# A change to a kernel

A Trainium2 kernel in raw Bass. Each change is traced through the code before it is run; then its result is given, and at the end why.

## The inputs

From the reference program:

~~~python
D_MODEL = 1024
BATCH = 1
SEQ = 256
DEPTH = 2
N_MIXERS = 2
SB_HEADS = 16
SB_HEAD_DIM = D_MODEL // SB_HEADS
Q_BLOCK = 128
RET_HEADS = 8
RET_QK_DIM = D_MODEL // RET_HEADS
RET_V_DIM = 2 * RET_QK_DIM
RET_CHUNK = 128
ROPE_BASE = 10000.0
N_EXPERTS = 16
N_GROUPS = 4
EXPERTS_PER_GROUP = N_EXPERTS // N_GROUPS
TOP_K = 2
D_EXPERT = D_MODEL // 2
N_SB = (DEPTH + 1) // 2
N_RET = DEPTH // 2
DEEPNORM_ALPHA = (2 * DEPTH) ** 0.25
DEEPNORM_BETA = (8 * DEPTH) ** -0.25
LN_EPS = 1e-5
DEPTH_2 = 1
SSM_WIDTH = D_MODEL // 2
SSM_GROUP = 16
SSM_GROUPS = SSM_WIDTH // SSM_GROUP
SSM_STATE = 64
DT_MIN = 1e-3
DT_MAX = 1e-1
ATTN_HEADS = 8
ATTN_KV_HEADS = 2
HEAD_DIM = 64
ATTN_WIDTH = ATTN_HEADS * HEAD_DIM
IDX_HEADS = 8
IDX_DIM = 32
TOPK_MAX = 256
ROPE_THETA = 10000.0
NEG_BIG = -1e30
PEER_HEADS = 8
PEER_KEYS = 128
PEER_EXPERTS = PEER_KEYS * PEER_KEYS
PEER_KEY_DIM = 128
PEER_TOPK = 16
PEER_CHUNK = 128
NORM_EPS = 1e-6
IN_WIDTH = sum(IN_SPLITS)
_drawn_inputs = setup_inputs
def setup_inputs(seed=0):
    out = dict(first_inputs(seed))
    for name, value in second_inputs(seed + 1).items():
        if name != "x":
            out[name + "_2"] = value
    return out
def setup_inputs(seed=0):
    import zlib
    import numpy as np
    out = dict(_drawn_inputs(seed))
    spreads = {}
    factors = {'ret_gn_g': 2.8,
     'a_re_2': 200.0,
     'norm_f_g_2': 22.945,
     'a_im_2': 30.376,
     'log_dt_2': 30.824,
     'b_re_2': 37.92,
     'b_im_2': 37.152,
     'c_re_2': 35.232,
     'c_im_2': 38.168}
    for name, (base, spread) in spreads.items():
        noise = np.random.default_rng([zlib.crc32(name.encode()), seed]).standard_normal(out[name].shape)
        drawn = base * np.exp(spread * noise) if base else spread * noise
        out[name] = __import__('jax').numpy.asarray(drawn.astype(out[name].dtype))
    for name, factor in factors.items():
        out[name] = (out[name] * factor).astype(out[name].dtype)
    return out
~~~

## The kernel

This version passes the check below. Parts that the changes do not touch are left out, as marked.

~~~python
from contextlib import ExitStack
import concourse.bass as bass
import numpy as np
from concourse import mybir
from concourse.alu_op_type import AluOpType as ALU
F32 = mybir.dt.float32
I32 = mybir.dt.int32
BF16 = mybir.dt.bfloat16
F32R = mybir.dt.float32r
U32 = mybir.dt.uint32
ACT = mybir.ActivationFunctionType
AX = mybir.AxisListType
P = 128
T = 256
TT = T // P
D = 1024
# ... lines 17 to 23 stand in the diff
RMS_EPS = 1e-6
SB_HEADS = 16
SB_DIM = D // SB_HEADS
RET_HEADS = 8
RET_V = 2 * D // RET_HEADS
EXPERTS = 16
GROUPS = 4
PER_GROUP = EXPERTS // GROUPS
# ... lines 32 to 40 left out
START = {}
# ... lines 42 to 45 left out
CHUNKS = _n
# ... lines 47 to 52 left out
class Core:
    def __init__(self, nc, ctx, inputs):
        self.nc = nc
        self.ctx = ctx
        self.A = inputs
        self.fetched = 0
        self.bank = ctx.enter_context(nc.psum_tensor("bank", [P, 8, 512], F32))
        self.consts = self.sb("consts", [P, 7, P])
        self.ident = self.consts[:, 0, :]
        self.tri_neg = self.consts[:, 1, :]
        self.ones_neg = self.consts[:, 2, :]
# ... lines 64 to 70 left out
        self.landed = [nc.alloc_semaphore(f"landed{s}") for s in range(RING)]
        self.chunk_used = nc.alloc_semaphore("chunk_used")
# ... lines 73 to 75 left out
    def sb(self, name, shape, dt=F32):
        return self.ctx.enter_context(self.nc.sbuf_tensor(name, shape, dt))
# ... lines 78 to 87 left out
    def step(self, ins):
        self.n += 1
        ins.then_inc(self.sem, 1)
        return ins
    def settle(self):
        self.eng.wait_ge(self.sem, self.n)
    def do(self, ins):
        self.step(ins)
        self.settle()
def fetch_chunks(sp, K, upto):
    upto = min(upto, CHUNKS)
    for n in range(K.fetched, upto):
        if n >= RING:
            sp.wait_ge(K.chunk_used, n - RING + 1)
        size = SHORT.get(n, CHUNK)
        sp.dma_start(K.ring[:, n % RING, 0:size], K.A["stream"][n, :, 0:size]).then_inc(K.landed[n % RING], 16)
    K.fetched = max(K.fetched, upto)
def wait_chunk(pe, K, n):
    pe.wait_ge(K.landed[n % RING], 16 * (n // RING + 1))
def feature_product(pe, K, n, xT, bank0, slot=None, land=None):
    if n is not None:
        slot, land = n % RING, 16 * (n // RING + 1)
# ... lines 110 to 116 left out
def token_product(pe, K, n, xT, banks, cols=COLS, kt=KD, start=True, stop=True):
    wait_chunk(pe, K, n)
    w = K.ring[:, n % RING, 0:kt * cols].rearrange("p (k c) -> p k c", k=kt)
    for tt in range(TT):
# ... lines 121 to 124 left out
def load_stage(K, scope):
    nc = K.nc
    K.ring = scope.enter_context(nc.sbuf_tensor("ring", [P, RING, CHUNK], F32))
    K.silu_c = scope.enter_context(nc.sbuf_tensor("silu_c", [P, KD], F32))
    K.c_wide = scope.enter_context(nc.sbuf_tensor("c_wide", [P, KD, P], F32))
# ... lines 130 to 132 left out
        def _(sp):
            sp.dma_start(K.silu_c[:], K.A["c_cols"]).then_inc(c_in, 16)
            fetch_chunks(sp, K, RING)
        @block.scalar
        def _(act):
            act.dma_start(K.consts[:], K.A["consts"]).then_inc(K.loaded, 16)
            act.dma_start(K.x[:], K.A["x_tokens"]).then_inc(K.loaded, 16)
            act.wait_ge(c_in, 16)
            act.activation(K.silu_c[:], K.silu_c[:], ACT.Silu).then_inc(act_done, 1)
        @block.vector
        def _(dve):
            dve.wait_ge(act_done, 1)
            dve.tensor_copy(K.c_wide[:], K.silu_c[:].unsqueeze(2).to_broadcast([P, KD, P])).then_inc(wide_done, 1)
            dve.wait_ge(wide_done, 1)
class AdaLN:
    def __init__(self, K, name):
        self.K, self.name, self.row = K, name, ADA_ROW[name]
        self.bias_in, self.h_ready, self.turned, self.evac = (
            K.sem(f"{name}_{s}") for s in ("bias_in", "h", "turned", "evac"))
# ... lines 152 to 157 left out
        K, n0 = self.K, START[self.name]
# ... lines 159 to 169 left out
        K, n0 = self.K, START[self.name]
# ... lines 171 to 176 left out
        for tt in range(TT):
# ... lines 178 to 185 left out
        def _(sp):
            fetch_chunks(sp, K, next_start(name) + RING)
        @block.scalar
        def _(act):
            ada.bias(act, slice(0, 3 * D))
            evacuate_turned(act, K, ada.turned, ada.evac)
        @block.tensor
        def _(pe):
            ada.tensor(pe)
        @block.vector
        def _(dve):
            ada.vector(dve, Chain(dve, K.sem(f"{name}_dve")), 1)
    ada.h_scope.close()
def turn_tokens(pe, K, h, h_ready, turned):
    for tt in range(TT):
# ... lines 201 to 210 left out
def layer_norm_stage(K, name, row, project, following=None):
# ... lines 212 to 216 left out
        sb = lambda n, s: stage.enter_context(nc.sbuf_tensor(f"{name}_{n}", s, F32))
# ... lines 218 to 222 left out
        def _(sp):
            sp.dma_start(g_row[:], K.A["ln_g"][row:row + 1, :].to_broadcast([P, D])).then_inc(rows_in, 16)
            sp.dma_start(b_row[:], K.A["ln_b"][row:row + 1, :].to_broadcast([P, D])).then_inc(rows_in, 16)
            if ada:
                fetch_chunks(sp, K, next_start(following) + RING)
        @block.tensor
        def _(pe):
            if project is not None:
                project(pe)
            if ada:
                ada.tensor(pe, y_read)
# ... lines 234 to 272 left out
def stick_breaking_stage(K):
    nc = K.nc
    n0 = START["sb_in"]
    W = T + P
    act_done, dve_done, q_zeroed, zeroed = (K.sem(f"sb_{s}") for s in ("act_done", "dve_done", "q_zeroed", "v_zeroed"))
    with ExitStack() as stage:
        sb = lambda n, s: stage.enter_context(nc.sbuf_tensor(f"sb_{n}", s, F32))
        oT = sb("oT", [P, KD, T])
        heads = stage.enter_context(ExitStack())
        sb = lambda n, s: heads.enter_context(nc.sbuf_tensor(f"sb_{n}", s, F32))
# ... lines 283 to 285 left out
        with nc.Block() as block:
            @block.sync
            def _(sp):
                fetch_chunks(sp, K, START["sb_out"] + RING)
            @block.gpsimd
            def _(pool):
                pool.memset(vz[:], 0.0).then_inc(zeroed, 1)
# ... lines 293 to 303 left out
            def empty(eng, i, done):
# ... lines 305 to 309 left out
                for j in range(6):
# ... lines 311 to 318 left out
                    for half in range(2):
                        lo = half * SB_DIM
# ... lines 321 to 330 left out
            def _(act):
                empty(act, 0, act_done)
            @block.vector
            def _(dve):
                dve.memset(qz[:], 0.0).then_inc(q_zeroed, 1)
                empty(dve, 1, dve_done)
# ... lines 337 to 432 left out
def moe_stage(K, layer, ada, following=None):
    nc = K.nc
    h = ada.h
    name = f"moe{layer}"
    n0, n_end = START[name], next_start(name)
    s_ = lambda s: K.sem(f"{name}_{s}")
    small_in, logits_made, exp_ready, exp_made, group_ready, ranks_made, weights_ready, flag_ready = (
        s_(s) for s in ("small_in", "logits", "exp_ready", "exp_made", "group", "ranks", "weights", "flag"))
    silu_done, prod_done, hidden_done, chain, spread, copied = (
# ... lines 442 to 455 stand in the diff
        pairs = sb("pairs", [P, TT * GROUPS, 6])
        col = sb("col", [P, 9, TT])
        grp = sb("grp", [P, 4, TT, GROUPS])
        group = sb("group", [P, TT, GROUPS])
        rank_in = sb("rank_in", [P, TT, GROUPS])
        order = sb("order", [P, GROUPS])
        flag = sb("flag", [P, 1], I32)
        top = sb("top", [P, TT, 8])
        top_i = sb("top_i", [P, TT, 8], U32)
        top_f = sb("top_f", [P, TT, 8])
        pick = sb("pick", [P, 2, EXPERTS])
        comb = sb("comb", [P, TT, P])
# ... lines 468 to 474 stand in the diff
                                   router_b[:].unsqueeze(1).to_broadcast([P, TT, EXPERTS]), ALU.add))
            c.do(dve.tensor_reduce(col[:, 0, :], lg[:], AX.X, ALU.max))
            dve.tensor_tensor(pr[:], lg[:], bc(col[:, 0, :], EXPERTS), ALU.subtract).then_inc(exp_ready, 1)
            dve.wait_ge(exp_made, 1)
            c.do(dve.tensor_reduce(col[:, 1, :], ex[:], AX.X, ALU.add))
# ... lines 480 to 491 left out
            dve.tensor_tensor(group[:], grp[:, 2, :, :], bc(col[:, 3, :], GROUPS), ALU.is_equal).then_inc(group_ready, 1)
# ... lines 493 to 520 left out
        def combine(dve, c):
            for tt in range(TT):
                for m in range(2):
                    c.step(dve.tensor_scalar(pick[:, m, :], K.iota[:, 0:EXPERTS], top_f[:, tt, m:m + 1],
                                             col[:, 6 + m, tt:tt + 1], ALU.is_equal, ALU.mult))
# ... lines 526 to 674 stand in the diff
            def down(slot, land, e_parity, start, stop):
                pe.wait_ge(K.landed[slot], land)
                w = K.ring[:, slot, :].rearrange("p (k c) -> p k c", k=4)
                for tt in range(TT):
                    for k in range(4):
                        for dh in range(2):
# ... lines 681 to 683 left out
                last.then_inc(K.chunk_used, 1)
            pe.wait_ge(weights_ready, 1)
            for tt in range(TT):
                last = pe.transpose(K.bank[:, 1, tt * P:(tt + 1) * P], comb[:, tt, :], K.ident)
            last.then_inc(made, 1)
            pe.wait_ge(wide_ready, 1)
            for n in range(EXPERTS // 2):
                if n >= 4:
                    pe.wait_ge(copied, n - 3)
# ... lines 693 to 696 left out
            pe.wait_ge(silu_done, 2)
            feature_product(pe, K, n0 + 2, K.hT, 4)
            pe.wait_ge(prod_done, 2)
            feature_product(pe, K, n0 + 3, K.hT, 6)
            pe.wait_ge(hidden_done, 1)
            pe.wait_ge(copied, 8)
            down((n0 + 4) % RING, 16 * ((n0 + 4) // RING + 1), 0, True, False)
            with pe.Fori(0, LOOPS) as i:
# ... lines 705 to 711 stand in the diff
                    feature_product(pe, K, None, K.hT, 6, slot[1], land[1])
                    pe.wait_ge(hidden_done, 2 * i + (2 + r))
                    down(slot[2], land[2], 1 - r, False, False)
            pe.wait_ge(hidden_done, EXPERTS)
            down((n_end - 1) % RING, 16 * ((n_end - 1) // RING + 1), 1, False, True)
        def scalar_dense(act):
            def silu_gate(e, gate_chunks):
                act.wait_ge(K.chunk_used, gate_chunks)
                for j in range(2):
                    if not (isinstance(e, int) and e == 0):
                        act.wait_ge(prod_done, 2 * e - 1 + j)
                    act.activation(gated[:, j, :], K.bank[:, 4 + j, :], ACT.Silu).then_inc(silu_done, 1)
            for n in range(EXPERTS // 2):
                act.wait_ge(spread, n + 1)
                act.activation(w_all[:, 2 * n:2 * n + 2, :], K.bank[:, n % 4, :].rearrange("p (e t) -> p e t", e=2),
                               ACT.Copy, scale=-1.0).then_inc(copied, 1)
# ... lines 728 to 732 left out
        def vector_dense(dve, c):
            def make_hidden(e, parity, up_chunks):
# ... lines 735 to 745 left out
                dve.tensor_tensor(hid[:, parity, :, :], prod[:], w.unsqueeze(1).to_broadcast([P, 4, T]),
                                  ALU.mult).then_inc(hidden_done, 1)
            combine(dve, c)
            dve.wait_ge(made, 1)
            dve.tensor_tensor(diag[:], K.bank[:, 1, 0:T].unsqueeze(1).to_broadcast([P, EXPERTS, T]),
                              K.ident[:, 0:EXPERTS].unsqueeze(2).to_broadcast([P, EXPERTS, T]),
                              ALU.mult).then_inc(wide_ready, 1)
# ... lines 753 to 757 left out
        with nc.Block() as block:
            @block.sync
            def _(sp):
                sp.dma_start(router[:], K.A["router_w"]).then_inc(small_in, 16)
                sp.dma_start(router_b[:], K.A["router_b"].to_broadcast([P, EXPERTS])).then_inc(small_in, 16)
                LOOPS = (n_end - n0 - RING) // RING
                assert K.fetched == n0 + RING and (n_end - n0) % RING == 0
# ... lines 765 to 772 stand in the diff
            def _(pe):
                pe.wait_ge(small_in, 32)
                for tt in range(TT):
                    for k in range(KD):
                        last = pe.matmul(K.bank[:, 0, tt * EXPERTS:(tt + 1) * EXPERTS], K.hT[:, k, tt * P:(tt + 1) * P],
# ... lines 778 to 784 left out
                pe.matmul(K.bank[:, 3, 0:GROUPS], K.ones_neg, group[:, 1, :], start=False, stop=True).then_inc(ranks_made, 1)
# ... lines 786 to 822 left out
def retention_stage(K):
    nc = K.nc
    n0 = START["ret_in"]
    s_ = lambda s: K.sem(f"ret_{s}")
# ... lines 827 to 829 left out
    var_ready, std_ready, out_ready, turned, oT_ready, gate_ready = (
        s_(s) for s in ("var", "std", "out", "turned", "oT", "gate"))
    with ExitStack() as stage:
        sb = lambda n, s, dt=F32: stage.enter_context(nc.sbuf_tensor(f"ret_{n}", s, dt))
        qkT = sb("qkT", [P, 2 * KD, T])
        heads = stage.enter_context(ExitStack())
        sb = lambda n, s, dt=F32: heads.enter_context(nc.sbuf_tensor(f"ret_{n}", s, dt))
# ... lines 837 to 845 left out
        with nc.Block() as block:
# ... lines 847 to 849 left out
            def _(sp):
                sp.dma_start(pos, K.A["positions"].to_broadcast([P, T])).then_inc(pos_in, 16)
                sp.dma_start(freq[:], K.A["inv_freq"]).then_inc(pos_in, 16)
                sp.dma_start(decay[:], K.A["decay"]).then_inc(small_in, 16)
                sp.dma_start(o[:, 1, :], K.A["ret_gn_g"].to_broadcast([P, 2 * D])).then_inc(gn_in, 16)
                fetch_chunks(sp, K, START["ret_out"] + RING)
# ... lines 856 to 874 left out
            def source(j, i):
# ... lines 876 to 892 left out
            def _(dve):
# ... lines 894 to 907 left out
                for j in range(12):
# ... lines 909 to 916 left out
                    else:
                        dve.wait_ge(act_done, j + 1)
                        dve.wait_ge(gn_in, 16)
                        cols = slice((j - 8) * 512, (j - 7) * 512)
# ... lines 921 to 949 left out
            def _(act):
                for h in range(RET_HEADS):
                    act.wait_ge(o_made, h + 1)
                    act.activation(o[:, :, h * RET_V:(h + 1) * RET_V], obank(h).rearrange("p (t e) -> p t e", t=TT),
                                   ACT.Copy).then_inc(o_copied, 1)
                act.wait_ge(var_ready, 1)
                act.activation(std[:], mv[:, :, :, 1], ACT.Sqrt, bias=eps[:]).then_inc(std_ready, 1)
# ... lines 957 to 1000 left out
            def _(act):
                for b in range(0, 8, 2):
                    act.wait_ge(turned, b + 1)
                    act.activation(qkT[:, 2 * b:2 * b + 2, :], K.bank[:, b, :].rearrange("p (k t) -> p k t", k=2), ACT.Copy)
            @block.vector
            def _(dve):
                for b in range(1, 8, 2):
                    dve.wait_ge(turned, b + 1)
                    dve.tensor_copy(qkT[:, 2 * b:2 * b + 2, :], K.bank[:, b, :].rearrange("p (k t) -> p k t", k=2))
# ... lines 1010 to 1016 left out
def rms_norm_turn_stage(K, name, gain, before=None, keep=None, out=None):
    nc = K.nc
    row_in, chain, ss_ready, std_ready, h_ready, turned, evac = (
        K.sem(f"{name}_{s}") for s in ("row_in", "dve", "ss", "std", "h", "turned", "evac"))
    with ExitStack() as stage, nc.Block() as block:
        sb = lambda n, s: stage.enter_context(nc.sbuf_tensor(f"{name}_{n}", s, F32))
# ... lines 1023 to 1025 left out
        def _(sp):
            sp.dma_start(g_row[:], K.A[gain].to_broadcast([P, D])).then_inc(row_in, 16)
            if out is not None:
                sp.wait_ge(h_ready, TT)
                sp.dma_start(out, h[:]).then_inc(K.stored, 16)
                sp.wait_ge(K.stored, 16)
# ... lines 1032 to 1042 left out
            def _(pe):
                turn_tokens(pe, K, h, h_ready, turned)
# ... lines 1045 to 1060 left out
def projection_and_s5_stage(K, S):
    nc = K.nc
    n0 = START["in2"]
    act_done, dve_done, swapped, rotated, rope_in, zeroed, chain, gates_done, pool_chain = (
        K.sem(f"in2_{s}") for s in ("act_done", "dve_done", "swapped", "rotated", "rope_in", "zeroed", "dve", "gates", "pool"))
    s_ = lambda s: K.sem(f"s5_{s}")
    small_in, trig_ready, trig_done, b_ready, turned, b_copied = (
        s_(s) for s in ("small_in", "trig_ready", "trig_done", "b_ready", "turned", "b_copied"))
    bu_made, w_used, s_ready, y_made, y_taken, tab_ready, tab_done = (
        s_(s) for s in ("bu_made", "w_used", "s_ready", "y_made", "y_taken", "tab_ready", "tab_done"))
    NT = S5_TILES
    with ExitStack() as stage, nc.Block() as block:
# ... lines 1073 to 1075 left out
        sb = lambda n, s: stage.enter_context(nc.sbuf_tensor(f"s5_{n}", s, F32))
# ... lines 1077 to 1267 left out
        def take(dve, c, n):
            dve.wait_ge(y_made, 4 * n + 4)
            dve.scalar_tensor_tensor(y[:, n, :], S.uT[:, n, :], d_skip[:, n:n + 1], K.bank[:, 4 + n % 2, 0:T],
                                     ALU.mult, ALU.add).then_inc(y_taken, 1)
        def s5_vector_start(dve, c):
            C = lambda i: col[:, i, :]
# ... lines 1274 to 1350 left out
        def _(pe):
            project_tensor(pe)
            s5_tensor(pe)
        @block.scalar
        def _(act):
            s5_scalar_start(act)
            project_scalar(act)
            s5_scalar(act)
        @block.vector
        def _(dve):
            c = Chain(dve, chain)
            s5_vector_start(dve, c)
            project_vector(dve, c)
            s5_vector(dve, c)
SEL = 64
TAKEN = -3e38
def sparse_attention_stage(K, S):
    nc = K.nc
    s_ = lambda s: K.sem(f"dsa_{s}")
    idx_made, relu_done, score_ready, score_masked, pick_ready, pick_masked, chain = (
        s_(s) for s in ("idx_made", "relu", "score", "score_masked", "pick", "pick_masked", "dve"))
    l_made, l_used, max_ready, exp_done, p_ready, turned, pT_ready, o_made, o_copied = (
        s_(s) for s in ("l_made", "l_used", "max", "exp", "p", "turned", "pT", "o_made", "o_copied"))
    with ExitStack() as stage, nc.Block() as block:
        sb = lambda n, s, dt=F32: stage.enter_context(nc.sbuf_tensor(f"dsa_{n}", s, dt))
# ... lines 1376 to 1471 left out
        def _(dve):
# ... lines 1473 to 1523 left out
            def take(n):
                tt, j = units[n]
                dve.wait_ge(o_made, n + 1)
                dve.tensor_copy(S.yaT[:, j, tt * P:(tt + 1) * P], K.bank[:, 4 + n % 2, 0:P]).then_inc(o_copied, 1)
# ... lines 1528 to 1534 left out
def join_stage(K, S):
    nc = K.nc
    s_ = lambda s: K.sem(f"join_{s}")
    gelu_done, sig_done, y_ready, chain, m_ready, turned, evac = (
        s_(s) for s in ("gelu", "sig", "y", "dve", "m", "turned", "evac"))
    with ExitStack() as stage, nc.Block() as block:
# ... lines 1541 to 1543 left out
        def _(sp):
            fetch_chunks(sp, K, next_start("w_out2") + RING)
        @block.scalar
        def _(act):
            act.activation(S.yT[:], S.yT[:], ACT.Gelu_apprx_tanh).then_inc(gelu_done, 1)
            act.wait_ge(K.chunk_used, n_glu + 1)
            act.activation(sig[:], K.bank[:, 0:2, :].rearrange("p b (c t) -> p (b c) t", c=2), ACT.Sigmoid).then_inc(sig_done, 1)
            evacuate_turned(act, K, turned, evac)
# ... lines 1552 to 1576 left out
        def _(dve):
# ... lines 1578 to 1581 left out
            product = lambda b: K.bank[:, b:b + 4, :].rearrange("p (t b) c -> p t (b c)", t=TT)
# ... lines 1583 to 1594 left out
        sb = lambda n, s: scope.enter_context(nc.sbuf_tensor(n, s, F32))
# ... lines 1596 to 1605 left out
PK_HEADS = 8
PK = 128
TOP = 16
U_SLOTS = 4
V_SLOTS = 3
def peer_query_stage(K, scores):
    nc = K.nc
    n_wq, n_keys = START["peer_wq"], START["peer_keys"]
    act_done, dve_done, s_made = (K.sem(f"peerq_{s}") for s in ("act_done", "dve_done", "s_made"))
    with ExitStack() as stage, nc.Block() as block:
        qT = stage.enter_context(nc.sbuf_tensor("peer_qT", [P, 2 * PK_HEADS, T], F32))
        @block.tensor
        def _(pe):
            for j in range(4):
                feature_product(pe, K, n_wq + j, K.hT, 2 * j)
            wait_chunk(pe, K, n_keys)
            keys = K.ring[:, n_keys % RING, 0:2048].rearrange("p (m n) -> p m n", n=PK)
            for n in range(8):
                tt, g = n // 4, n % 4
                for done in (act_done, dve_done):
                    done_to = max(g, n // 2) + 1
                    pe.wait_ge(done, done_to)
# ... lines 1628 to 1634 left out
        def _(act):
            for j in range(4):
                act.wait_ge(K.chunk_used, n_wq + j + 1)
                act.activation(qT[:, 4 * j:4 * j + 2, :], tiles(2 * j), ACT.Copy).then_inc(act_done, 1)
            for n in range(0, 8, 2):
                act.wait_ge(s_made, n + 1)
                act.activation(scores[:, n // 4, n % 4 * 512:(n % 4 + 1) * 512], K.bank[:, n, :], ACT.Copy)
        @block.vector
        def _(dve):
            for j in range(4):
                dve.wait_ge(K.chunk_used, n_wq + j + 1)
                dve.tensor_copy(qT[:, 4 * j + 2:4 * j + 4, :], tiles(2 * j + 1)).then_inc(dve_done, 1)
            for n in range(1, 8, 2):
                dve.wait_ge(s_made, n + 1)
                dve.tensor_copy(scores[:, n // 4, n % 4 * 512:(n % 4 + 1) * 512], K.bank[:, n, :])
# ... lines 1650 to 1655 left out
def peer_stage(K, scores, scores_scope):
    nc = K.nc
    s_ = lambda s: K.sem(f"peer_{s}")
# ... lines 1659 to 1661 left out
        s_(s) for s in ("u_used", "gelu", "dve", "sel", "exp_ready", "exp_done"))
    with ExitStack() as stage:
# ... lines 1664 to 1666 left out
        sb = lambda n, s, dt=F32: route.enter_context(nc.sbuf_tensor(f"peer_{n}", s, dt))
# ... lines 1668 to 1676 left out
        hot = sb("hot", [P, TOP, TOP])
        col = sb("col", [P, 2, PK_HEADS])
        with nc.Block() as block:
            @block.sync
            def _(sp):
                for i in range(U_SLOTS):
                    sp.dma_start(u[:, i, :, :], K.A["peer_u"][i]).then_inc(u_in[i], 16)
                with sp.Fori(0, PK // U_SLOTS - 1) as g:
                    for i in range(U_SLOTS):
                        sp.wait_ge(u_used, g * U_SLOTS + (i + 1))
                        sp.dma_start(u[:, i, :, :], K.A["peer_u"][g * U_SLOTS + (U_SLOTS + i)]).then_inc(u_in[i], 16)
# ... lines 1688 to 1715 left out
            def _(dve):
                c = Chain(dve, chain)
                wide = lambda a: a.unsqueeze(2).to_broadcast([P, PK_HEADS, TOP])
# ... lines 1719 to 1754 left out
        sb = lambda n, s, dt=F32: hots.enter_context(nc.sbuf_tensor(f"peer_{n}", s, dt))
        selT = sb("selT", [P, 2, T])
        QT = 4
# ... lines 1758 to 1761 left out
        turned, selT_done, hot_ready, g_made, g_used = (s_(s) for s in ("turned", "selT", "hot", "g_made", "g_used"))
        neg_ready, away_made, b_ready = (s_(s) for s in ("neg", "away", "b_ready"))
        with nc.Block() as block:
            @block.sync
            def _(sp):
                for i in range(V_SLOTS):
                    sp.dma_start(v[:, i, :], K.A["peer_v"][i]).then_inc(v_in[i], 16)
# ... lines 1769 to 1784 left out
            def _(act):
# ... lines 1786 to 1788 left out
                def one_hot(b, first, count, used=None):
                    for q in range(QT):
                        at = bass.ds(first + q, 1) if used is not None else slice(first + q, first + q + 1)
# ... lines 1792 to 1832 left out
        BUFS = 3
        hi_ready, lo_ready, used = (s_(s) for s in ("hi", "lo", "used"))
        split = lambda n, shape: stage.enter_context(nc.sbuf_tensor(f"peer_{n}", [P, BUFS] + shape, F32R))
# ... lines 1836 to 1875 left out
            def _(act):
                def high(n, i, land):
                    act.wait_ge(v_in[i], land)
                    act.wait_ge(used, n + 1)
                    act.activation(h_hi[:, i % BUFS, :], h_tile(n), ACT.Copy)
                    act.activation(v_hi[:, i % BUFS, :], v[:, i, :], ACT.Copy).then_inc(hi_ready, 1)
                tiles(act, high)
            @block.vector
            def _(dve):
                def low(n, i, land):
                    dve.wait_ge(v_in[i], land)
                    dve.wait_ge(hi_ready, n + 1)
                    b = i % BUFS
                    dve.tensor_tensor(h_lo[:, b, :], h_tile(n), h_hi[:, b, :].bitcast(F32), ALU.subtract)
                    dve.tensor_tensor(v_lo[:, b, :], v[:, i, :], v_hi[:, b, :].bitcast(F32), ALU.subtract).then_inc(lo_ready, 1)
# ... lines 1891 to 1893 left out
        K = Core(nc, ctx, inputs)
# ... lines 1895 to 1917 left out
    rows, cols = w.shape
# ... lines 1919 to 1922 left out
    rows, cols = w.shape
# ... lines 1924 to 1950 left out
    before = np.exp((n + 1.0 + P - 1.0 - m) * lg)
# ... lines 1952 to 1959 left out
    stream = []
# ... lines 1961 to 1973 left out
    stream = np.concatenate(stream)
# ... lines 1975 to 2025 left out
~~~

## The check

Each version is built for the chip and then run in the instruction-level simulator with its race detector on. The run must end, and the outputs must be finite and agree with the reference within bounds. A version can fail by a data race, a semaphore race, a deadlock, NaN or inf, wrong values, a read of memory that it has not written, or a refusal by the build. The simulator fills memory that was never written with NaN and refuses most reads of bytes that still belong to an earlier tile. The race detector takes semaphore waits and drains, with what follows from them, as order. Queue order serves between TensorE's matmuls and transposes, except in the row-tile case below; on another engine it does not order a compute instruction's write after an earlier compute instruction's read, whatever the distance. It also counts as data races, when nothing orders them, two engines on one PSUM bank and 32-partition quadrant, reads included; two matmuls from different row tiles of one tiling mode into one bank and quadrant; and two Pool instructions in which different Q7 cores both read or both write the same 16 partitions, the cores being counted from each operand's start partition. A wait on an engine's compute instruction covers its earlier compute instructions. Most reads of SBUF or PSUM bytes last written under another tensor's name are refused, padding included.

## Change 1, to the kernel above

~~~diff
--- before.py
+++ after.py
@@ -17,7 +17,7 @@
 KD = D // P
 CHUNK = 4096
 COLS = CHUNK // KD
-RING = 6
+RING = 3
 DEPTH = 2
 ALPHA = float((2 * DEPTH) ** 0.25)
 LN_EPS = 1e-5
@@ -442,14 +442,18 @@
         s_(s) for s in ("silu", "prod", "hidden", "dve", "spread", "copied"))
     with ExitStack() as stage:
         sb = lambda n, s, dt=F32: stage.enter_context(nc.sbuf_tensor(f"{name}_{n}", s, dt))
-        tokens = sb("tokens", [P, EXPERTS * T])
-        wide = sb("wide", [P, EXPERTS * T])
-        weights = sb("slot_w", [P, EXPERTS, P])
-        hid = sb("hid", [P, 2, 4, T])
+        w_room = sb("w_room", [P, EXPERTS * T])
+        room = sb("room", [P, EXPERTS * T])
         hot = sb("hot", [P, TT, GROUPS, P])
         hotT = sb("hotT", [P, GROUPS, T])
         eq = sb("eq", [P, TT, P])
-        zero = sb("zero", [P, COLS], BF16)
+        gated_s, hidden_s = sb("gated_s", [P, COLS]), sb("hidden_s", [P, COLS])
+        slot_w = sb("slot_w", [P, EXPERTS])
+        Q = 4
+        split = lambda n, shape: stage.enter_context(nc.sbuf_tensor(f"{name}_{n}", [P] + shape, F32R))
+        w_hi, w_lo = split("w_hi", [Q, CHUNK // Q]), split("w_lo", [Q, CHUNK // Q])
+        slots_hi, slots_lo = split("slots_hi", [KD * P]), split("slots_lo", [KD * P])
+        hid_hi, hid_lo = split("hid_hi", [4 * P]), split("hid_lo", [4 * P])
         router = sb("router", [P, KD, EXPERTS])
         router_b = sb("router_b", [P, EXPERTS])
         lg, pr, ex = (sb(n, [P, TT, EXPERTS]) for n in ("lg", "pr", "ex"))
@@ -468,7 +472,6 @@
         def route(dve, c):
             bc = lambda a, n: a.unsqueeze(2).to_broadcast([P, TT, n])
             c.step(dve.memset(comb[:], 0.0))
-            c.step(dve.memset(zero[:], 0.0))
             c.step(dve.tensor_scalar(order[:], K.iota[:, 0:GROUPS], -1.0, float(GROUPS), ALU.mult, ALU.add))
             dve.wait_ge(logits_made, 1)
             c.do(dve.tensor_tensor(lg[:], K.bank[:, 0, 0:TT * EXPERTS].rearrange("p (t e) -> p t e", t=TT),
@@ -526,149 +529,210 @@
                 c.settle()
                 c.do(dve.tensor_tensor(comb[:, tt, 0:EXPERTS], pick[:, 0, :], pick[:, 1, :], ALU.add))
             dve.sem_inc(weights_ready, 1)
-        made, scattered, hot_ready, wide_ready, taken = (s_(s) for s in ("made", "scattered", "hot_ready", "wide", "taken"))
-        slots = tokens[:].rearrange("p (k g s) -> p k g s", k=KD, g=GROUPS)
-        slot_comb = wide[:].rearrange("p (t e s) -> p t e s", t=TT, e=EXPERTS)
-        y_g, hotT_g = wide[:, 0:D], wide[:, D:D + T]
-        gated_s, prod_s = hid[:, 1, 0:2, :].rearrange("p a b -> p (a b)"), hid[:, 1, 2:4, :].rearrange("p a b -> p (a b)")
-        hid_s = hid[:, 0, :, :].rearrange("p (a b) (c s) -> p a (b c) s", a=2, s=P)
-        FIRST = 14
-        def place(i, r, m):
-            c = n0 + max(3 * r - 1, 0) + m if i is None else n0 + 3 * (PER_GROUP + r) - 1 + m
-            land = 16 * (c // RING + 1)
-            return c % RING, land if i is None else 3 * PER_GROUP // RING * 16 * i + land
-        def expert(i, r):
+        made, spread_w, hot_ready, wide_ready, gathered, slots_h, slots_l = (
+            s_(s) for s in ("made", "spread_w", "hot_ready", "wide", "gathered", "slots_h", "slots_l"))
+        hi_done, lo_done, q_used, turned, hid_h, hid_l, taken = (
+            s_(s) for s in ("hi", "lo", "q_used", "turned", "hid_h", "hid_l", "taken"))
+        y_all = w_room[:].rearrange("p (g d) -> p g d", g=GROUPS)
+        LAST_DOWN = n_end - 1 - n0
+        def number(i, r):
             return r if i is None else PER_GROUP * i + (PER_GROUP + r)
+        def chunk(i, r, m):
+            if i is None:
+                return max(3 * r - 1, 0) + m, 0
+            return 3 * (PER_GROUP + r) - 1 + m, 3 * PER_GROUP * i
         def tensor_gathered(pe):
-            pe.sem_inc(scattered, 1)
+            pe.sem_inc(q_used, Q)
             pe.wait_ge(hot_ready, TT)
+            def gather(i):
+                for k in range(KD):
+                    for tt in range(TT):
+                        if i is None:
+                            one = hot[:, tt, 0, :]
+                        else:
+                            one = hot[:, tt, bass.ds(i + 1, 1), :].rearrange("p o s -> p (o s)")
+                        last = pe.matmul(K.bank[:, 2 + k // 4, k % 4 * P:(k % 4 + 1) * P], h[:, tt, k * P:(k + 1) * P],
+                                         one, start=(tt == 0), stop=(tt == 1))
+                last.then_inc(gathered, 1)
+            gather(None)
             for g in range(GROUPS):
                 for tt in range(TT):
-                    last = pe.transpose(K.bank[:, g // 2, (g % 2) * T + tt * P:(g % 2) * T + (tt + 1) * P],
+                    last = pe.transpose(K.bank[:, 4 + g // 2, (g % 2) * T + tt * P:(g % 2) * T + (tt + 1) * P],
                                         hot[:, tt, g, :], K.ident)
-                if g % 2:
-                    last.then_inc(made, 1)
-            for k in range(KD):
-                if k >= 6:
-                    pe.wait_ge(copied, k - 5)
+            last.then_inc(made, 1)
+            pe.wait_ge(weights_ready, 1)
+            for g in range(GROUPS):
+                mine = slice(g * PER_GROUP, (g + 1) * PER_GROUP)
                 for tt in range(TT):
-                    last = pe.matmul(K.bank[:, (2 + k) % 8, :], h[:, tt, k * P:(k + 1) * P],
-                                     hot[:, tt, :, :].rearrange("p g s -> p (g s)"), start=(tt == 0), stop=(tt == 1))
-                last.then_inc(made, 1)
-            for n in range(4):
-                pe.wait_ge(copied, 3 + n)
-                for tt in range(TT):
-                    pe.wait_ge(wide_ready, tt + 1)
-                    last = pe.matmul(K.bank[:, 2 + n, :], K.ones_neg, slot_comb[:, tt, 4 * n:4 * n + 4, :],
-                                     start=(tt == 0), stop=(tt == 1))
-                last.then_inc(made, 1)
-            pe.wait_ge(copied, FIRST)
-            for b in range(4):
-                pe.matmul(K.bank[:, b, :], zero[:, 0:P], zero[:], start=True, stop=False)
+                    last = pe.matmul(K.bank[:, 6, mine], hot[:, tt, g, :], comb[:, tt, mine], start=(tt == 0), stop=(tt == 1))
+            last.then_inc(spread_w, 1)
+            def quarters(c, product):
+                for q in range(Q):
+                    pe.wait_ge(lo_done, Q * c[1] + (Q * c[0] + q + 1))
+                    product(q, w_hi[:, q, :], w_lo[:, q, :]).then_inc(q_used, 1)
             def up_product(i, r, m):
-                slot, land = place(i, r, m)
-                pe.wait_ge(K.landed[slot], land)
-                w = K.ring[:, slot, :].rearrange("p (k c) -> p k c", k=KD)
-                for c in range(4):
-                    for k in range(KD):
-                        x = slots[:, k, 0, :] if i is None else slots[:, k, bass.ds(i + 1, 1), :].rearrange("p o s -> p (o s)")
-                        last = pe.matmul(K.bank[:, 4 + m, c * P:(c + 1) * P], w[:, k, c * P:(c + 1) * P], x,
-                                         start=(k == 0), stop=(k == KD - 1))
-                last.then_inc(K.chunk_used, 1)
-            def down_product(slot, land, r):
-                pe.wait_ge(K.landed[slot], land)
-                w = K.ring[:, slot, :].rearrange("p (k c) -> p k c", k=4)
+                def product(q, high, low):
+                    for k in (2 * q, 2 * q + 1):
+                        x_high, x_low = slots_hi[:, k * P:(k + 1) * P], slots_lo[:, k * P:(k + 1) * P]
+                        cols = slice(k % 2 * COLS, (k % 2 + 1) * COLS)
+                        pe.matmul(K.bank[:, m, :], x_high, high[:, cols], start=(k == 0), stop=False)
+                        pe.matmul(K.bank[:, m, :], x_high, low[:, cols], start=False, stop=False)
+                        last = pe.matmul(K.bank[:, m, :], x_low, high[:, cols], start=False, stop=(k == KD - 1))
+                    return last
+                quarters(chunk(i, r, m), product)
+            def turn_hidden(e):
+                pe.wait_ge(hidden_done, e)
                 for k in range(4):
-                    for dh in range(2):
-                        last = pe.matmul(K.bank[:, 6 + dh, :], hid_s[:, r % 2, k, :], w[:, k, dh * 512:(dh + 1) * 512],
-                                         start=(r == 0 and k == 0), stop=(r == PER_GROUP - 1 and k == 3))
-                last.then_inc(K.chunk_used, 1)
-            def scatter(count, stop):
-                pe.wait_ge(taken, count)
-                for tt in range(TT):
-                    for dh in range(2):
-                        last = pe.matmul(K.bank[:, 2 * tt + dh, :], hotT_g[:, tt * P:(tt + 1) * P],
-                                         y_g[:, dh * 512:(dh + 1) * 512], start=False, stop=stop)
-                last.then_inc(scattered, 1)
+                    last = pe.transpose(K.bank[:, 4, k * P:(k + 1) * P], hidden_s[:, k * P:(k + 1) * P], K.ident)
+                last.then_inc(turned, 1)
+            def down_product(c, e, r):
+                def product(q, high, low):
+                    x_high, x_low = hid_hi[:, q * P:(q + 1) * P], hid_lo[:, q * P:(q + 1) * P]
+                    for x, w, first, final in ((x_high, high, True, False), (x_high, low, False, False), (x_low, high, False, True)):
+                        for dh in range(2):
+                            last = pe.matmul(K.bank[:, 6 + dh, :], x, w[:, dh * 512:(dh + 1) * 512],
+                                             start=(first and r == 0 and q == 0),
+                                             stop=(final and r == PER_GROUP - 1 and q == Q - 1))
+                    return last
+                pe.wait_ge(hid_l, e)
+                quarters(c, product)
             def experts(i):
                 for r in range(PER_GROUP):
-                    first = i is None and r == 0
-                    e = expert(i, r)
-                    if not first:
+                    e = number(i, r)
+                    if r == 0 and i is not None:
+                        gather(i)
+                        down_product(chunk(i, -1, 2), PER_GROUP * i + (PER_GROUP - 1), 2)
+                    if r == 0:
+                        pe.wait_ge(slots_l, 1 if i is None else i + 2)
+                    if i is not None or r:
                         pe.wait_ge(silu_done, e)
                     up_product(i, r, 0)
-                    if not first:
-                        pe.wait_ge(prod_done, e)
+                    if i is not None or r:
+                        turn_hidden(e)
                     up_product(i, r, 1)
-                    if i is not None and r == 1:
-                        scatter(i + 1, False)
-                    if not first:
-                        pe.wait_ge(hidden_done, e)
-                        down_product(*place(i, r, 2), (r - 1) % PER_GROUP)
+                    if r < PER_GROUP - 1 and (i is not None or r):
+                        if r == 1 and i is not None:
+                            pe.wait_ge(taken, i + 1)
+                        down_product(chunk(i, r, 2), e, (r - 1) % PER_GROUP)
             experts(None)
             with pe.Fori(0, GROUPS - 1) as i:
                 experts(i)
-            pe.wait_ge(hidden_done, EXPERTS)
-            down_product((n_end - 1) % RING, 16 * ((n_end - 1) // RING + 1), PER_GROUP - 1)
-            scatter(GROUPS, True)
+            down_product((LAST_DOWN - 1, 0), EXPERTS - 1, PER_GROUP - 2)
+            turn_hidden(EXPERTS)
+            down_product((LAST_DOWN, 0), EXPERTS, PER_GROUP - 1)
+            pe.wait_ge(taken, GROUPS)
+            for tt in range(TT):
+                for dh in range(2):
+                    for g in range(GROUPS):
+                        pe.matmul(K.bank[:, 2 * tt + dh, :], hotT[:, g, tt * P:(tt + 1) * P],
+                                  y_all[:, g, dh * 512:(dh + 1) * 512], start=(g == 0), stop=(g == GROUPS - 1))
         def scalar_gathered(act):
-            outs = [hotT[:, 0:2, :], hotT[:, 2:4, :]] + [slots[:, k, :, :] for k in range(KD)]
-            for n, out in enumerate(outs):
-                act.wait_ge(made, n + 1)
-                act.activation(out, K.bank[:, n % 8, :].rearrange("p (a b) -> p a b", a=out.shape[1]), ACT.Copy).then_inc(copied, 1)
-            for n in range(4):
-                act.wait_ge(made, len(outs) + n + 1)
-                act.activation(weights[:, 4 * n:4 * n + 4, :], K.bank[:, 2 + n, :].rearrange("p (e s) -> p e s", e=4),
-                               ACT.Copy, scale=-1.0).then_inc(copied, 1)
-            def take(g, used):
-                act.wait_ge(K.chunk_used, used)
-                act.wait_ge(scattered, g + 1)
-                source = hotT[:, g, :] if isinstance(g, int) else hotT[:, bass.ds(g, 1), :].rearrange("p o t -> p (o t)")
-                act.activation(hotT_g, source, ACT.Copy)
-                act.activation(y_g, K.bank[:, 6:8, :].rearrange("p b c -> p (b c)"), ACT.Copy).then_inc(taken, 1)
+            def high(c, after=None):
+                at = n0 + c[0]
+                for q in range(Q):
+                    if q == 0:
+                        act.wait_ge(K.landed[at % RING], 16 * (at // RING + 1) if isinstance(c[1], int) else
+                                    16 * (3 * PER_GROUP // RING) * c[2] + 16 * (at // RING + 1))
+                    act.wait_ge(q_used, Q * c[1] + (Q * c[0] + q + 1))
+                    act.activation(w_hi[:, q, :], K.ring[:, at % RING, q * CHUNK // Q:(q + 1) * CHUNK // Q],
+                                   ACT.Copy).then_inc(hi_done, 1)
+                    if after and q in after:
+                        after[q]()
+            def of(i, r, m):
+                return chunk(i, r, m) + (i,)
+            def slots_high(i):
+                act.wait_ge(gathered, 1 if i is None else i + 2)
+                act.activation(slots_hi[:], K.bank[:, 2:4, :].rearrange("p b c -> p (b c)"), ACT.Copy).then_inc(slots_h, 1)
+            def hidden_high(e):
+                act.wait_ge(turned, e)
+                act.activation(hid_hi[:], K.bank[:, 4, :], ACT.Copy).then_inc(hid_h, 1)
+            def silu_gate(i, r, e):
+                c = chunk(i, r, 0)
+                act.wait_ge(q_used, Q * c[1] + (Q * c[0] + 2 * Q))
+                if i is not None or r:
+                    act.wait_ge(hidden_done, e)
+                act.activation(gated_s[:], K.bank[:, 0, :], ACT.Silu).then_inc(silu_done, 1)
+            def take(g, done):
+                act.wait_ge(q_used, done)
+                out = y_all[:, g, :] if isinstance(g, int) else y_all[:, bass.ds(g, 1), :].rearrange("p o d -> p (o d)")
+                act.activation(out, K.bank[:, 6:8, :].rearrange("p b c -> p (b c)"), ACT.Copy).then_inc(taken, 1)
+            slots_high(None)
+            act.wait_ge(made, 1)
+            act.activation(hotT[:].rearrange("p g t -> p (g t)"), K.bank[:, 4:6, :].rearrange("p b c -> p (b c)"), ACT.Copy).then_inc(copied, 1)
             def experts(i):
                 for r in range(PER_GROUP):
-                    first = i is None and r == 0
-                    e = expert(i, r)
-                    act.wait_ge(K.chunk_used, n0 + 1 if first else 3 * e + n0)
-                    if not first:
-                        act.wait_ge(prod_done, e)
-                    act.activation(gated_s, K.bank[:, 4, :], ACT.Silu).then_inc(silu_done, 1)
-                    if i is not None and r == 0:
-                        take(i, 3 * PER_GROUP * i + (n0 + 3 * PER_GROUP + 2))
+                    e = number(i, r)
+                    if r == 0 and i is not None:
+                        high(of(i, -1, 2), {1: lambda: slots_high(i)})
+                    if r == 1 and i is not None:
+                        high(of(i, r, 0), {1: lambda: take(i, Q * 3 * PER_GROUP * i + Q * (3 * PER_GROUP + 3))})
+                    else:
+                        high(of(i, r, 0))
+                    after = {2: lambda: silu_gate(i, r, e)}
+                    if i is not None or r:
+                        after[1] = lambda: hidden_high(e)
+                    high(of(i, r, 1), after)
+                    if r < PER_GROUP - 1 and (i is not None or r):
+                        high(of(i, r, 2))
             experts(None)
             with act.Fori(0, GROUPS - 1) as i:
                 experts(i)
-            take(GROUPS - 1, n_end)
-        def vector_gathered(dve, c):
+            high((LAST_DOWN - 1, 0, None))
+            high((LAST_DOWN, 0, None), {1: lambda: hidden_high(EXPERTS)})
+            take(GROUPS - 1, Q * (LAST_DOWN + 2))
+        def vector_gathered(dve, c_):
             for tt in range(TT):
                 dve.tensor_tensor(hot[:, tt, :, :], eq[:, tt, :].unsqueeze(1).to_broadcast([P, GROUPS, P]),
                                   group[:, tt, :].unsqueeze(2).to_broadcast([P, GROUPS, P]), ALU.mult).then_inc(hot_ready, 1)
-            combine(dve, c)
-            for tt in range(TT):
-                dve.tensor_tensor(slot_comb[:, tt, :, :], eq[:, tt, :].unsqueeze(1).to_broadcast([P, EXPERTS, P]),
-                                  comb[:, tt, 0:EXPERTS].unsqueeze(2).to_broadcast([P, EXPERTS, P]), ALU.mult).then_inc(wide_ready, 1)
+            combine(dve, c_)
+            def low(c, after=None):
+                at = n0 + c[0]
+                for q in range(Q):
+                    dve.wait_ge(hi_done, Q * c[1] + (Q * c[0] + q + 1))
+                    dve.tensor_tensor(w_lo[:, q, :], K.ring[:, at % RING, q * CHUNK // Q:(q + 1) * CHUNK // Q],
+                                      w_hi[:, q, :].bitcast(F32), ALU.subtract).then_inc(lo_done, 1)
+                    if after and q in after:
+                        after[q]()
+                dve.wait_ge(lo_done, Q * c[1] + (Q * c[0] + Q))
+                dve.sem_inc(K.chunk_used, 1)
+            def slots_low(i):
+                dve.wait_ge(slots_h, 1 if i is None else i + 2)
+                dve.tensor_tensor(slots_lo[:], K.bank[:, 2:4, :].rearrange("p b c -> p (b c)"), slots_hi[:].bitcast(F32),
+                                  ALU.subtract).then_inc(slots_l, 1)
+            def hidden_low(e):
+                dve.wait_ge(hid_h, e)
+                dve.tensor_tensor(hid_lo[:], K.bank[:, 4, :], hid_hi[:].bitcast(F32), ALU.subtract).then_inc(hid_l, 1)
+            def make_hidden(i, r, e, c=None):
+                c = c or chunk(i, r, 1)
+                dve.wait_ge(q_used, Q * c[1] + (Q * c[0] + 2 * Q))
+                dve.wait_ge(silu_done, e + 1)
+                if i is not None or r:
+                    dve.wait_ge(turned, e)
+                w = slot_w[:, e:e + 1] if isinstance(e, int) else slot_w[:, bass.ds(e, 1)]
+                dve.scalar_tensor_tensor(hidden_s[:], K.bank[:, 1, :], w, gated_s[:], ALU.mult, ALU.mult).then_inc(hidden_done, 1)
+            slots_low(None)
+            dve.wait_ge(spread_w, 1)
+            c_.do(dve.tensor_copy(slot_w[:], K.bank[:, 6, 0:EXPERTS]))
             def experts(i):
                 for r in range(PER_GROUP):
-                    first = i is None and r == 0
-                    e = expert(i, r)
-                    dve.wait_ge(K.chunk_used, n0 + 2 if first else 3 * e + (n0 + 1))
-                    dve.wait_ge(silu_done, e + 1)
-                    if not first:
-                        dve.wait_ge(hidden_done, e)
-                    dve.tensor_tensor(prod_s, gated_s, K.bank[:, 5, :], ALU.mult).then_inc(prod_done, 1)
-                    dve.wait_ge(prod_done, e + 1)
-                    if first:
-                        dve.wait_ge(copied, FIRST)
-                    w = weights[:, e, :] if i is None else weights[:, bass.ds(e, 1), :].rearrange("p o s -> p (o s)")
-                    dve.tensor_tensor(hid_s[:, r % 2, :, :], prod_s.rearrange("p (c s) -> p c s", c=4),
-                                      w.unsqueeze(1).to_broadcast([P, 4, P]), ALU.mult).then_inc(hidden_done, 1)
+                    e = number(i, r)
+                    if r == 0 and i is not None:
+                        low(chunk(i, -1, 2), {1: lambda: slots_low(i), 2: lambda: make_hidden(i, -1, PER_GROUP * i + (PER_GROUP - 1))})
+                    if r == 1 and i is None:
+                        low(chunk(i, r, 0), {1: lambda: make_hidden(None, 0, 0)})
+                    else:
+                        low(chunk(i, r, 0))
+                    low(chunk(i, r, 1), {1: lambda: hidden_low(e)} if i is not None or r else None)
+                    if r < PER_GROUP - 1 and (i is not None or r):
+                        low(chunk(i, r, 2), {1: lambda: make_hidden(i, r, e)})
             experts(None)
             with dve.Fori(0, GROUPS - 1) as i:
                 experts(i)
-        w_all = tokens[:].rearrange("p (e t) -> p e t", e=EXPERTS)
-        diag = wide[:].rearrange("p (e t) -> p e t", e=EXPERTS)
-        room = weights[:].rearrange("p e s -> p (e s)")
+            low((LAST_DOWN - 1, 0), {1: lambda: make_hidden(None, PER_GROUP - 1, EXPERTS - 1, (LAST_DOWN - 2, 0))})
+            low((LAST_DOWN, 0), {1: lambda: hidden_low(EXPERTS)})
+        w_all = w_room[:].rearrange("p (e t) -> p e t", e=EXPERTS)
+        diag = room[:].rearrange("p (e t) -> p e t", e=EXPERTS)
+        hid = room[:, 2048:4096].rearrange("p (b k t) -> p b k t", b=2, k=4)
         gated, prod = room[:, 0:1024].rearrange("p (j c) -> p j c", j=2), room[:, 1024:2048].rearrange("p (c t) -> p c t", c=4)
         LOOPS = (EXPERTS - 2) // 2
         def tensor_dense(pe):
@@ -705,7 +769,7 @@
                 for r in range(2):
                     c = n0 + 5 + 3 * r
                     slot = [(c + m) % RING for m in range(3)]
-                    land = [16 * i + 16 * ((c + m) // RING + 1) for m in range(3)]
+                    land = [16 * (6 // RING) * i + 16 * ((c + m) // RING + 1) for m in range(3)]
                     pe.wait_ge(silu_done, 4 * i + (4 + 2 * r))
                     feature_product(pe, K, None, K.hT, 4, slot[0], land[0])
                     pe.wait_ge(prod_done, 4 * i + (4 + 2 * r))
@@ -765,8 +829,8 @@
                 with sp.Fori(0, LOOPS) as i:
                     for j in range(RING):
                         slot = (n0 + j) % RING
-                        sp.wait_ge(K.chunk_used, 6 * i + (n0 + j + 1))
-                        sp.dma_start(K.ring[:, slot, :], K.A["stream"][6 * i + (n0 + RING + j)]).then_inc(K.landed[slot], 16)
+                        sp.wait_ge(K.chunk_used, RING * i + (n0 + j + 1))
+                        sp.dma_start(K.ring[:, slot, :], K.A["stream"][RING * i + (n0 + RING + j)]).then_inc(K.landed[slot], 16)
                 K.fetched = n_end
                 fetch_chunks(sp, K, n_end + RING)
             @block.tensor
~~~

### Trace

1. Hunks in order.
 - `RING` goes from 6 to 3. This touches `K.ring`, the `landed` list, every `n % RING` and every `fetch_chunks(..., X + RING)`.
 - The `moe_stage` tensors change. `tokens`, `wide`, `weights`, `hid` and `zero` go. `w_room`, `room`, `gated_s`, `hidden_s`, `slot_w` and six F32R halves come.
 - The memset of `zero` is removed.
 - The gathered path is rewritten with semaphores `hi`, `lo`, `q_used`, `turned`, `hid_h`, `hid_l`, `taken`, `slots_h`, `slots_l`, `gathered`, `spread_w`, on banks 0 to 7.
 - The dense path's `land` gets the factor `6 // RING`. The sync loop uses `RING * i`.

2. Space. Removed per partition: 16+16+8+8+1 = 49 KiB, plus 48 KiB of ring. Added: 32 KiB of rooms, 4 KiB of gated and hidden, 32 KiB of weight halves, 8 KiB of slots and 4 KiB of hidden halves, about 80 KiB. The stage shrinks by about 17 KiB, so space is no concern.

3. Chunk numbering in the gathered path. With `i` None: r=0 uses 0, 1; r=1 uses 2, 3, 4; r=2 uses 5, 6, 7; r=3 uses 8, 9. Trip i=0 begins with `chunk(i, -1, 2)` = 10, then 11, 12, 13, and so on to 20, 21. Trip 1 begins at 22 = 10+12. Trip 2 ends at 45, and the tail takes 46 and 47. All 48 chunks are used once, in the same order on PE, ACT and DVE. A trip shifts 12 chunks and 12 % 3 = 0, so the fixed slot holds; the landing count grows by 16*4 per trip, as `16 * (3 * PER_GROUP // RING) * c[2]` says.

4. Can a quarter be overwritten while PE reads it? PE adds Q=4 to `q_used` first, then one per quarter. ACT waits for `4c+q+1`, so 4(c-1)+q+1 quarters are consumed, which includes quarter q of chunk c-1. DVE follows `hi_done` and PE follows `lo_done`. DVE increments `chunk_used` only after `lo_done` 4c+4, and each low waited for the matching high, so both ring readers are finished. This closes.

5. Do the hooks block each other? ACT in chunk 1 after q=2 waits for `q_used` 8, which is chunk 0 complete, and PE can reach it. DVE in chunk 2 after q=1 waits for `q_used` 12, which is chunk 1, then `silu_done` 1. PE then does `turn_hidden(1)` after chunk 2. ACT's `hidden_high(1)` sits in chunk 3 after q=1, and PE has not stalled on anything later. Middle trip i=0: DVE in chunk 10 waits for `q_used` 44, chunk 9 complete, and `silu_done` 4. ACT's take in chunk 14 waits for 60, chunks 0 to 13 complete. PE waits for `taken` 1 before chunk 16. In the tail, take waits for 4*49 = 196 = 4+192. No cycle appears.

6. PSUM banks. Bank 0 is rewritten after `silu_done` e. Bank 1 is rewritten after `hidden_done` e. Bank 4 is rewritten after `hid_l`, since `down_product` waits for it before the next turn. Banks 2 and 3 are rewritten by `gather(i)` after the earlier `slots_l` wait. Bank 6 holds the spread weights until `c_.do(dve.tensor_copy(slot_w...))`, and the first down waits for `hid_l` 1, later on DVE. Each `start` in bank 6 or bank 2 comes after the previous column group has finished, so the PSUM page's rule that a start clears the whole bank's bits harms no open group.

7. `hotT` is read from banks 4 and 5 by ACT. The first turn on PE waits for `hidden_done` 1, which follows `silu_done` 1, later on ACT. The final products into banks 0 to 3 follow `taken` 4. Ordered.

8. Dense aliasing: `gated`, `prod` and `hid` now lie in `room` with `diag`. ACT writes `gated` only after eight copies, each behind `spread`, so PE has finished reading `diag`. DVE's writes follow `silu_done`. The landing factor is right: 6 chunks per trip put 2 in each of 3 slots, hence 32 per trip.

9. The sync loop: (48-3)/3 = 15 trips of 3 transfers, plus 3 already fetched, gives 48. The assertion holds, since 48 % 3 = 0.

10. Does every other stage still get its chunks? The sole producer printed is `fetch_chunks`, and a lookahead of `RING` past a stage's start was 6 and is now 3. `stick_breaking_stage`, `retention_stage`, `layer_norm_stage` with `ada`, and `moe_stage` all fetch within their own blocks, so they replenish.

11. `peer_query_stage` consumes `for j in range(4): feature_product(pe, K, n_wq + j, ...)` and then `wait_chunk(pe, K, n_keys)`: five chunks. The stage opens directly with `@block.tensor`, and no sync body is printed in it. The last printed fetch before it is in `join_stage`: `fetch_chunks(sp, K, next_start("w_out2") + RING)`. Taking the stage after `w_out2` to be `peer_wq`, RING 6 issued n_wq to n_wq+4, clipped by `min(upto, CHUNKS)`, so all five were present. RING 3 issues only n_wq, n_wq+1 and n_wq+2.

12. Following it: products j=0, 1, 2 run. At j=3 the slot is (n_wq+3) % 3, the same as n_wq's, and the required landing is one transfer (16) higher. No DMA adds it. PE waits for ever, then ACT and DVE wait on `chunk_used` n_wq+4. Is there a refill in `rms_norm_turn_stage`? Its printed sync body loads `g_row` and stores `out`, nothing from the stream.

13. The same question for `projection_and_s5_stage`: no printed line there fetches. The input projection is several chunks long, and its predecessor now leaves only three. Its sync body and the chunk count are left out, so this possibly earlier starvation stays open.

14. Weighing. The rewritten gathered path is ordered and its counts agree. The global ring change starves stages that relied on six chunks of lookahead. On the printed lines, PE waits for a chunk never requested, on every schedule. Residual doubt is a fetch in omitted lines 1628 to 1634 or 1650 to 1655. The forecast is a deadlock.

Verdict before the run: it deadlocks (chance of passing: 17 in 100).

### Result

The version deadlocked.

~~~text
DeadlockException: Deadlock detected!
simulate(): machine quiescent with 50 timeline(s) still parked — deadlock:
  core 0 I-9573: parked on SemWait { wait: SyncWait { sync_type: semaphore, id: 101, ant_name: Some("landed1"), wait_mode: sem_ge_imm, wait_value: Some(864), wait_reg: None }, receive_overhead_ns: 29 }
  core 0 I-9663: parked on SemWait { wait: SyncWait { sync_type: semaphore, id: 103, ant_name: Some("chunk_used"), wait_mode: sem_ge_imm, wait_value: Some(161), wait_reg: None }, receive_overhead_ns: 8 }
[cut]
~~~

## Trying a fix

Steps 11 and 12 found it. Slot 1 at 864 means chunk 160, the 54th landing there; `chunk_used` 161 likely waits for it too, so `n_wq` is likely 157. The message is cut. `peer_query_stage` must refill after consumption: a longer fetch in `join_stage` would wait inside its block.

~~~diff
--- before.py
+++ after.py
@@ -1679,4 +1679,7 @@
     with ExitStack() as stage, nc.Block() as block:
         qT = stage.enter_context(nc.sbuf_tensor("peer_qT", [P, 2 * PK_HEADS, T], F32))
+        @block.sync
+        def _(sp):
+            fetch_chunks(sp, K, n_keys + 1)
         @block.tensor
         def _(pe):
~~~

The new sync body requests the two missing chunks after `chunk_used` shows that the old contents of their slots are consumed, so both landings become reachable. PE's increments stay in order, and no tensor is added. Every earlier stage evidently ran to its end, which suggests that their refills suffice. What remains is a fault that the deadlock hid: a later lookahead, a race reported only at the end, or wrong values from the split products. A pass is likely. Chance of passing: 83 in 100.

The patched version passed the check.

The run confirms that the added sync body supplies the missing transfers, and that no second fault lay behind the deadlock in this check; the patched version was not run on a chip. The patch cures the fault and keeps `RING = 3` with the gathered rewrite. Its waits in `fetch_chunks` only protect slots still in use. The value of `n_wq` and the absence of another sync body rested on left-out lines.

## Why change 1 failed

The deciding rule is that a `wait_ge` never passes until its semaphore reaches the value it waits for; it comes from the code and the message. Before the change the join fetch was bounded at six chunks past `n_wq`, clipped by `min(upto, CHUNKS)`, so the stage needed no fetch of its own. A chip would hang too (not run): the Trainium skill's page "Debugging Trainium Hangs" lists unsatisfiable semaphore waits as a cause.

The trace in hindsight. The forecast was right, and steps 11 and 12 decided it. Step 10 is false in "The sole producer printed is `fetch_chunks`": the `moe_stage` sync loop also issues `sp.dma_start(K.ring[:, slot, :], ...)`, as step 9 itself counts. Steps 11 and 12 rested on left-out lines and on `peer_wq` following `w_out2`; the message and the added sync body bear them out. Step 13's doubt is settled: the run got past the input projection, and the patched version adds no fetch there.

To carry over. When a ring's depth is reduced, count for each stage without a fetch of its own how many chunks it consumes, and compare that with what the last fetch before that stage leaves issued.
